# A change to a kernel

A Trainium2 kernel in Tile. Each change is traced through the code before it is run; then its result is given, and at the end why.

## The reference

~~~python
import numpy as np
def setup_inputs():
    batch, seq, hidden, n_experts, expert_hidden = 16, 512, 512, 8, 2048
    return {
        "x": np.random.randn(batch, seq, hidden).astype(np.float32),
        "router_logits": np.random.randn(batch, seq, n_experts).astype(np.float32),
        "expert_weights": np.random.randn(n_experts, hidden, expert_hidden).astype(np.float32),
    }
def reference(x: np.ndarray, router_logits: np.ndarray,
              expert_weights: np.ndarray) -> np.ndarray:
    logits_max = np.max(router_logits, axis=-1, keepdims=True)
    probs = np.exp(router_logits - logits_max)
    probs = probs / np.sum(probs, axis=-1, keepdims=True)
    batch, seq, hidden = x.shape
    n_experts = expert_weights.shape[0]
    expert_hidden = expert_weights.shape[2]
    output = np.zeros((batch, seq, expert_hidden), dtype=np.float32)
    for e in range(n_experts):
        expert_out = np.matmul(x, expert_weights[e])
        output += probs[:, :, e:e+1] * expert_out
    return output.astype(np.float32)
import numpy as _np_drawn
_drawn = setup_inputs
def setup_inputs():
    _np_drawn.random.seed(117245765)
    return _drawn()
~~~

## The kernel

This version passes the check below. Parts that the changes do not touch are left out, as marked.

~~~python
from collections import deque
from contextlib import ExitStack, contextmanager
import concourse.bass as bass
import concourse.tile as tile
from concourse import bass_utils, mybir
from concourse.bass import ds, ts
from concourse._compat import with_exitstack
@with_exitstack
def kernel_body(
    ctx: ExitStack,
    tc: tile.TileContext,
    x: bass.AP,
    router_logits: bass.AP,
    expert_weights: bass.AP,
    out: bass.AP,
):
    nc = tc.nc
    P = 128
    f16 = mybir.dt.float16
    f32 = mybir.dt.float32
    ADD, SUB, MUL = mybir.AluOpType.add, mybir.AluOpType.subtract, mybir.AluOpType.mult
    AX = mybir.AxisListType.X
    B, S, H = x.shape
    E, _, EH = expert_weights.shape
    T = B * S
    C = H // P
    HE = E // 2
    NB = 512
    NH = EH // 2
    WARM = 10
    HQ = 256
    NHQ = T // HQ
    NI = NHQ // 2
# ... lines 34 to 36 left out
    dram = ctx.enter_context(tc.tile_pool(name="dram", bufs=1, space=bass.MemoryType.DRAM))
    wpool = ctx.enter_context(tc.tile_pool(name="wpool", bufs=15))
    zpool = ctx.enter_context(tc.tile_pool(name="zpool", bufs=8))
    spool = ctx.enter_context(tc.tile_pool(name="spool", bufs=3))
    xpool = ctx.enter_context(tc.tile_pool(name="xpool", bufs=10))
    hpool = ctx.enter_context(tc.tile_pool(name="hpool", bufs=12))
    cpool = ctx.enter_context(tc.tile_pool(name="cpool", bufs=1))
    K8 = 2 * C
    BLOCKS = ((0, 0), (1, 0), (0, 1), (1, 1))
    def x_tile():
        return xpool.tile([P, C, HQ], f16, name="xs", tag="x")
    def d_tile():
        return spool.tile([P, K8, HP], f16, name="d", tag="d")
    def h_tile(shape, dtype):
        return hpool.tile(shape, dtype, name="h", tag="h")
    def half():
        return h_tile([P, NB], f32)
    tiny = cpool.tile([P, 1], f32, name="tiny")
    nc.vector.memset(tiny, 0.0)
    nc.scalar.activation(out=tiny, in_=tiny, func=mybir.ActivationFunctionType.Exp)
    with tc.tile_pool(name="psum0", bufs=1, space=bass.MemoryType.PSUM) as psum0:
        zero = h_tile([P, NB], f16)
        nc.vector.memset(zero, 0.0)
        every = psum0.tile([P, 8, NB], f32, name="every")
        for i in range(WARM):
            nc.tensor.matmul(every[:, i % 8, :], zero[:, 0:P], zero, start=True, stop=True)
    psum = ctx.enter_context(tc.tile_pool(name="psum", bufs=6, space=bass.MemoryType.PSUM))
    last = {}
    ordered = [False]
    def note(i):
        last[i.ins.engine] = i.ins
        if ordered[0]:
            tc.keep_in_program_order(i)
    def dve(i):
        last[i.ins.engine] = i.ins
        tc.keep_in_program_order(i)
    act = dve
    def tt(o, a, b, op):
        dve(nc.vector.tensor_tensor(out=o, in0=a, in1=b, op=op))
    @contextmanager
    def behind():
        with ExitStack() as stack:
            for i in list(last.values()):
                stack.enter_context(tc.issue_after(i))
            yield
    def sp(o, i):
        note(nc.sync.dma_start(out=o, in_=i))
    def pool(o, i, **how):
        note(nc.gpsimd.dma_start(out=o, in_=i, **how))
    def bank():
        return psum.tile([P, NB], f32, name="ps", tag="ps")
    def bank2():
        return psum.tile([P, NB], f32, name="pt", tag="pt", bufs=2)
    def mm(ps, z, w, start, stop):
        note(nc.tensor.matmul(ps, z, w, start=start, stop=stop, skip_group_check=True))
    stored = {}
    def new_w():
        return wpool.tile([P, K8, NB], f16, name="w", tag="w")
    def new_u():
        return zpool.tile([P, K8, HQ], f16, name="u", tag="u", bufs=1)
    def new_z():
        return zpool.tile([P, K8, HQ], f16, name="z", tag="z")
    def cast_w(q, kn, e, t, parts=1):
        k, n = kn
        for c in range(0, C, C // parts):
            pool(t[:, ds(c, C // parts), :],
                 expert_weights[(q // 10 - 1) * HE + 2 * k + e, ds(c * P, C * P // parts),
                                ds((q % 10 - 1) * NH + n * NB, NB)].rearrange("(c p) n -> p c n", p=P))
    def cast_block(q, kn, t=None, parts=1):
        t = new_w() if t is None else t
        for e in range(2):
            cast_w(q, kn, e, t[:, ds(e * C, C), :], parts if e == 0 else 1)
        return t
    def kept_w(what, kn):
        if (what, kn) not in stored:
            stored[what, kn] = dram.tile([P, K8, NB], f16, name="wd")
        return stored[what, kn]
    def fetch_w(what, kn):
        t = new_w()
        note(nc.scalar.dma_start(out=t, in_=stored[what, kn]))
        return t
    def inner_sums(b, t7=None):
        w = {1: b[0, 0], 2: b[1, 0], 3: b[1, 1], 7: t7 or b[0, 1]}
        def step(p, x, y, rows):
            if p not in w:
                w[p] = new_w()
            tt(w[p][:, rows], x[:, rows], y[:, rows], SUB)
        every = ds(0, K8)
        return w, {5: lambda rows=every: step(5, b[0, 1], b[0, 0], rows),
                   6: lambda rows=every: step(6, b[1, 1], w[5], rows),
                   4: lambda rows=every: step(4, b[1, 0], w[6], rows),
                   7: lambda rows=every: step(7, b[1, 1], b[0, 1], rows)}
    def third_sums(w):
        t = new_w().rearrange("p (s c) (h n) -> p s c h n", s=2, h=2)
        t = {5: t[:, 0, :, 0], 6: t[:, 0, :, 1], 7: t[:, 1, :, 0], 4: t[:, 1, :, 1]}
        b = w.rearrange("p (k c) (h n) -> p k c h n", k=2, h=2)
        tt(t[5], b[:, 0, :, 1], b[:, 0, :, 0], SUB)
        tt(t[6], b[:, 1, :, 1], t[5], SUB)
        tt(t[7], b[:, 1, :, 1], b[:, 0, :, 1], SUB)
        tt(t[4], b[:, 1, :, 0], t[6], SUB)
        return {**t, 1: b[:, 0, :, 0], 2: b[:, 1, :, 0], 3: b[:, 1, :, 1]}
    def softmax(lg, J, pf):
        mx = h_tile([P, J], f32)
        dve(nc.vector.tensor_reduce(out=mx, in_=lg, axis=AX, op=mybir.AluOpType.max))
        tt(lg, lg, mx.unsqueeze(2).to_broadcast([P, J, E]), SUB)
        nc.scalar.activation(out=lg, in_=lg, func=mybir.ActivationFunctionType.Exp)
        sm = h_tile([P, J], f32)
        dve(nc.vector.tensor_reduce(out=sm, in_=lg, axis=AX, op=ADD))
        dve(nc.vector.reciprocal(out=sm, in_=sm))
        n = pf.shape[1]
        tt(pf, lg.rearrange("p j e -> p e j")[:, 0:n], sm.unsqueeze(1).to_broadcast([P, n, J]), MUL)
        return pf
# ... lines 149 to 151 left out
    ROWS = ("(p j) h -> p j h", "(j p) h -> p j h")
    def cast_x(j):
        pool(xs0[:, ds(j, 2), :], x_f[ds(j * HQ, HQ), :].rearrange(ROWS[j // 4], p=P))
    def load_lg0(t):
        rows = lg_f.rearrange("(q h) e -> q h e", h=2 * HQ)[ds(2 * t, 2), 0:HQ]
        tile_ = lg0[t].rearrange("p (q j) e -> p q j e", j=2)
        if t == 0:
            sp(tile_, rows.rearrange("q (p j) e -> p q j e", p=P))
        else:
            for q in range(2):
                sp(tile_[:, q], rows[q].rearrange("(j p) e -> p j e", p=P))
    keep5 = cpool.tile([P, HQ], f32, name="keep5")
# ... lines 164 to 167 left out
    ident = cpool.tile([P, P], f16, name="ident")
# ... lines 169 to 178 left out
    def early_p(t):
        if t == 0:
            return softmax(lg0[t], 4, cpool.tile([P, HE, 4], f16, name="ph0"))
        pf = softmax(lg0[t], 4, cpool.tile([P, HE, 4], f32, name="pf0"))
        odd = pf.rearrange("p e (q j) -> p e q j", j=2)[:, :, :, 1]
        tt(odd[:, 0:2], odd[:, 0:2], odd[:, 2:4], ADD)
        ph = cpool.tile([P, HE, 4], f16, name="ph1")
        dve(nc.vector.tensor_copy(ph, pf))
        return ph
    def diag(p):
        d = h_tile([P, 4, P], f16)
        tt(d, ident.unsqueeze(1).to_broadcast([P, 4, P]), p.to_broadcast([P, 4, P]), MUL)
        return d
    def evacuate(o, ps, i):
        if i % 2:
            act(nc.scalar.copy(o, ps))
        else:
            dve(nc.vector.tensor_copy(o, ps))
    z0 = [zpool.tile([P, HE, C, P], f16, name="z", tag="z") for j in range(4)]
    ph0 = [early_p(0)]
    def diag_e(e):
        return diag(ph0[0][:, e].unsqueeze(2))
    def early_z0(e, d):
        for j in range(4):
            ps = bank()
            for c in range(C):
                mm(ps[:, ds(c * P, P)], xs0[:, j, ds(c * P, P)], d[:, j], c == 0, c == C - 1)
            evacuate(z0[j][:, e], ps.rearrange("p (c t) -> p c t", c=C), j)
    ones = cpool.tile([P, P], f16, name="ones")
    nc.vector.memset(ones, 1.0)
    xp1 = [[xpool.tile([P, C, HQ], f16, name=name, tag="x") for name in ("xT", "pT")] for t in range(2)]
    def diag_j(j):
        return diag(ph0[1][:, :, ds(j % 4, 1)])
    def early_xp1(j, d):
        t, rows = j // 2 - 2, ds(j % 2 * P, P)
        ps = (bank, bank2)[j % 2]()
        for c in range(C):
            mm(ps[:, ds(c * P, P)], xs0[:, j, ds(c * P, P)], ident, c == 0, c == C - 1)
        evacuate(xp1[t][0][:, :, rows], ps.rearrange("p (c t) -> p c t", c=C), 0)
        ps = (bank, bank2)[j % 2]()
        mm(ps, ones, d.rearrange("p e t -> p (e t)"), True, True)
        evacuate(xp1[t][1][:, :, rows], ps.rearrange("p (e t) -> p e t", e=HE), 1)
    R = 4
    J = HQ // R
    p_dram = dram.tile([NHQ, 3 * HE, HQ], f16, name="p_dram")
    lg_v = lg_f.rearrange("(h r j) e -> r h j e", r=R, j=J)
    lg_all = h_tile([P, J, E], f32)
    def load_logits():
        dve(nc.vector.memset(lg_all[:, 0, 0:1], 0.0))
        dve(nc.vector.memset(lg0[1][:, 0, 0:1], 0.0))
        load_lg0(1)
        for r in range(R):
            sp(lg_all[ds(r * NHQ, NHQ)], lg_v[r])
# ... lines 232 to 244 left out
    kept = [dram.tile([2, HQ, NB], f32, name=f"kept_{i}") for i in range(NI)]
# ... lines 246 to 279 left out
    SLOT = 1.73
    STEPS = (1, 5, 6, 2, 7, 3, 4)
    HP = HQ // 2
    LAG, LATE, LATE_TWOS = 0.3, 2.6, 1.6
# ... lines 284 to 286 left out
        def __init__(self, cost, make):
            self.cost, self.make, self.done = cost, make, False
        def run(self):
            self.done = True
            clock["dve"] += self.cost
            self.make()
    def flush(task):
        while task is not None and not task.done:
            queue.popleft().run()
    def need(task):
        if task is not None and not task.done:
            flush(task)
            clock["pe"] = max(clock["pe"], clock["dve"])
    def later(cost, make, first=False):
        t = Task(cost, make)
        (queue.appendleft if first else queue.append)(t)
        return t
    def in_halves(make, first=False):
        if first:
            t = later(1.22, lambda: make(1), True)
            later(1.22, lambda: make(0), True)
            return t
        later(1.22, lambda: make(0))
        return later(1.22, lambda: make(1))
    def slack(slot=SLOT, lag=LAG, late=None):
        clock["dve"] = max(clock["dve"], clock["pe"])
        clock["pe"] += slot
        while queue and clock["dve"] < (clock["pe"] - lag if late is None else clock["pe"] + late - queue[0].cost):
            queue.popleft().run()
    def evacuated(cost=0.69):
        clock["dve"] = max(clock["dve"], clock["pe"]) + cost
    x_dram = {}
    class XBlock:
        by_hook = False
        def __init__(self, h, tile_=None):
            self.h, self.t, self.xs, self.new = h, tile_, None, tile_ is not None
        def begin(self):
            if self.t is None and self.h in x_dram:
                self.t = xpool.tile([P, C, HQ], f16, name="xT", tag="x")
                sp(self.t, x_dram[self.h])
            elif self.t is None:
                self.xs = xpool.tile([P, HQ // P, H], f16, name="xs", tag="x")
                pool(self.xs, x_f[ds(self.h * HQ, HQ), :].rearrange("(j p) h -> p j h", p=P))
        def finish(self):
            if self.xs is not None:
                self.t = xpool.tile([P, C, HQ], f16, name="xT", tag="x")
                for j in range(HQ // P):
                    note(nc.sync.dma_start_transpose(out=self.t[:, :, ds(j * P, P)], in_=self.xs[:, j, :]))
                self.xs, self.new = None, True
        def store(self):
            if self.new:
                x_dram[self.h] = dram.tile([P, C, HQ], f16, name=f"x_{self.h}")
                sp(x_dram[self.h], self.t)
                self.new = False
    class PBlock:
        by_hook = False
        def __init__(self, h, first, tile_=None):
            self.h, self.first, self.t = h, first, tile_
        def begin(self):
            if self.t is None:
                self.t = xpool.tile([P, HE, HQ], f16, name="pT", tag="x")
                sp(self.t, p_dram[self.h, ds(self.first, HE), :].partition_broadcast(P))
        def finish(self):
            pass
        store = finish
    def times(z, k, xb, pb):
        tt(z.rearrange("p (e c) t -> p e c t", e=2), xb.t.unsqueeze(1).to_broadcast([P, 2, C, HQ]),
           pb.t[:, ds(2 * k, 2)].unsqueeze(2).to_broadcast([P, 2, C, HQ]), MUL)
    class Left:
        def __init__(self, xb, pb, less=None, of=None, kept=None, onto=None):
            self.xb, self.pb, self.less, self.of, self.kept, self.onto = xb, pb, less, of, kept, onto
            self.t, self.task, self.s2, self.i = [None, None], {}, None, None
            self.by_hook = False
        def half(self, k):
            need(self.task[k])
            return self.t[k]
# ... lines 363 to 381 left out
        def queue_make(self, k):
            cost = 1.22 + (2.45 if self.less is not None else 0) + (0 if not (self.of or self.kept or self.onto) else 1.23)
            self.task[k] = later(cost, lambda: self.make(k))
        def queue_s2(self):
            def make():
                self.s2 = d_tile()
                tt(self.s2, self.t[0][:, :, ds(HP, HP)], self.t[0][:, :, ds(0, HP)], SUB)
            self.task["s2"] = later(0.69, make)
        def queue_i(self):
            def make():
                self.i = new_z()
                two = "p k (h t) -> p h k t"
                tt(self.i.rearrange(two, h=2), self.t[1].rearrange(two, h=2),
                   self.s2.unsqueeze(1).to_broadcast([P, 2, K8, HP]), SUB)
            self.task["i"] = later(1.22, make)
        def op(self, p):
            need(self.task[{1: 0, 5: 0, 6: "s2", 2: 1, 4: 1, 3: "i", 7: "i"}[p]])
            if p == 6:
                return self.s2
            t, i = {1: (self.t[0], 0), 5: (self.t[0], 1), 2: (self.t[1], 0), 4: (self.t[1], 1),
                    3: (self.i, 0), 7: (self.i, 1)}[p]
            return t[:, :, ds(i * HP, HP)]
# ... lines 404 to 406 left out
        def __init__(self, q):
            self.q, self.t = q, None
        def begin(self):
            self.t = new_w().rearrange("p k (two t) -> p (k two) t", two=2)
            sp(self.t, z_dram[self.q])
        def finish(self):
            pass
        def half(self, k):
            return self.t[:, ds(k * K8, K8), :]
        store = finish
    class ZHalves:
        def __init__(self, q):
            self.q, self.t = q, {}
        def begin(self, k):
            self.t[k] = new_z()
            sp(self.t[k], z_dram[self.q][:, ds(k * K8, K8), :])
        def half(self, k):
            return self.t[k]
    class LoadedLeft(Left):
        def __init__(self, xb, pb, kept, sources):
            super().__init__(xb, pb, kept=kept)
            self.sources = sources
        def load(self, k):
            self.t[k] = new_z()
            sp(self.t[k], self.sources[k])
        def queue_make(self, k):
            if k in self.sources:
                self.task[k] = None
            else:
                super().queue_make(k)
    class ZHalf:
        def __init__(self, q, place):
            self.q, self.place, self.t = q, place, None
        def begin(self):
            self.t = self.place()
            sp(self.t, z_dram[self.q][:, ds(K8, K8), :])
        def half(self, k):
            return self.t
    class Thirds:
        def __init__(self, a, b, weights, room=None, apart=True):
            self.a, self.b, self.weights, self.room, self.apart = a, b, weights, room, apart
            self.s, self.task = {}, {}
        def make(self, p):
            e0, e1 = ds(0, C), ds(C, C)
            a, b = self.a.t[0], self.b.t[0]
            if self.room is not None and p == 5:
                self.places = self.room()
            x, y, op = {5: (b[:, e0], b[:, e1], ADD), 6: (5, a[:, e0], SUB),
                        3: (a[:, e1], 6, SUB), 7: (a[:, e0], b[:, e0], SUB)}[p]
            o = h_tile([P, C, HQ], f16) if self.room is None else self.places[p]
            tt(o, *(self.s[v] if isinstance(v, int) else v for v in (x, y)), op)
            self.s[p] = o
# ... lines 459 to 471 left out
        def op(self, p, part):
            need(self.task[7])
            a, b = self.a.t[0], self.b.t[0]
            z = {1: a[:, 0:C], 2: a[:, C:K8], 4: b[:, C:K8]}.get(p)
            return (self.s[p] if z is None else z)[:, :, ds(part * HP, HP)]
    class Ones:
        def __init__(self, a, b, weights):
            self.a, self.b, self.weights, self.s, self.task = a, b, weights, {}, {}
        def make(self, p):
            e0, e1, rows = ds(0, C), ds(C, C), ds(0, HP)
            a, b = self.a.t[0], self.b.t[0]
            if p in (5, 3):
                self.place = x_tile().rearrange("p c (two t) -> p two c t", two=2)
            x, y, op = {5: (b[:, e0, rows], b[:, e1, rows], ADD), 6: (5, a[:, e0, rows], SUB),
                        3: (a[:, e1, rows], 6, SUB), 7: (a[:, e0, rows], b[:, e0, rows], SUB)}[p]
            o = self.place[:, 0 if p in (5, 3) else 1]
            tt(o, *(self.s[v] if isinstance(v, int) else v for v in (x, y)), op)
            self.s[p] = o
        def queue(self):
            for p in (5, 6, 3, 7):
                self.task[p] = later(0.42, lambda p=p: self.make(p))
        def op(self, r):
            need(self.task[7])
            if r in self.s:
                return self.s[r]
            left, e = {1: (self.a, 0), 2: (self.a, C), 4: (self.b, C)}[r]
            return left.t[0][:, ds(e, C), ds(0, HP)]
    class Right:
        def __init__(self, w=None, tasks=None):
            self.w, self.task = w, tasks or {}
        def build(self, b):
            self.w, sums = inner_sums(b)
            return sums
        def queue_sum(self, sums, p, first=False, halves=False):
            def make(*rows):
                flush(self.task.get({6: 5, 7: 5, 4: 6}.get(p)))
                sums[p](*rows)
            self.task[p] = in_halves(lambda e: make(ds(e * C, C)), first) if halves else later(2.29, make, first)
        def op(self, p):
            need(self.task.get(p))
            return self.w[p]
    class Twos:
        def __init__(self, a, b, weights):
            self.a, self.b, self.weights, self.s, self.task = a, b, weights, {}, None
        def make(self):
            e0, e1 = ds(0, C), ds(C, C)
            a, b = (left.t[1][:, :, ds(0, HP)] for left in (self.a, self.b))
            t = new_z().rearrange("p (s c) (two t) -> p s c two t", s=2, two=2)
            for i, (p, x, y, op) in enumerate(((5, b[:, e0], b[:, e1], ADD), (6, 5, a[:, e0], SUB),
                                               (3, a[:, e1], 6, SUB), (7, a[:, e0], b[:, e0], SUB))):
                self.s[p] = t[:, i // 2, :, i % 2]
                tt(self.s[p], *(self.s[v] if isinstance(v, int) else v for v in (x, y)), op)
        def queue(self):
            self.task = later(1.68, self.make)
        def op(self, r):
            need(self.task)
            if r in self.s:
                return self.s[r]
            left = self.b if r == 4 else self.a
            return left.op(2)[:, ds(0 if r == 1 else C, C), :]
    TN = {2: (0, 0), 3: (0, 1), 4: (1, 0), 7: (1, 1)}
    class Product:
        def __init__(self, right, left, sink, base=None, steps=STEPS):
            self.right, self.left, self.sink, self.base, self.steps = right, left, sink, base, steps
            self.loads, self.banks, self.o = [], {}, {}
            self.apart = self.two = False
        def step(self, p, place=None):
            b = "q" if p in (5, 3) else "b" if p == 2 else "x"
            if p in (1, 5):
                self.banks[b] = place or (bank if p == 1 else bank2)()
            z, w = self.left.op(p), self.right.op(p)
            for k in range(K8):
                mm(self.banks[b], z[:, k, :], w[:, k, :], p in (1, 5) and k == 0, k == K8 - 1)
        def post(self, p):
            x, q, b = (self.banks.get(n) for n in "xqb")
            if self.base is not None:
                self.post_on_base(p, x, q, b)
            else:
                self.post_alone(p, x, q, b)
            if p in TN:
                self.sink(TN[p], self.o[TN[p]])
# ... lines 553 to 587 left out
    KEPT_Z = 14
    ORDER_7 = (14, 0, 2, 4, 6, 8, 10, 12)
    ND = 7
    ON_BASE = 14
    WITH_KEPT = (5, 1, 7, 9)
    def out_rows(q, odd, cols, tn):
        t, n = tn
        return out_f[ds((2 * q + odd) * HQ + t * HP, HP), ds(cols * NH + n * NB, NB)]
    def to_out(q, odd, cols, **how):
        return lambda tn, o: pool(out_rows(q, odd, cols, tn), o, **how)
    class Base:
        def __init__(self, source):
            self.source, self.t = source, {}
        def fetch(self, tn):
            self.t[tn] = half()
            sp(self.t[tn], self.source(tn))
        def __call__(self, tn):
            return self.t[tn]
    INNER = ((0, 0), (1, 1), (0, 1), (1, 0))
    stages = []
    hooks, late, wait_for = {}, {}, {}
    def at(stage, slot, make):
        hooks.setdefault((stage, slot), []).append(make)
    def add(*products):
        stages.append(products)
        return len(stages) - 1
    right = {r: Right() for r in (2, 5, 6, 7, 4, 3)}
    right[1] = Right(w, {p: Task(2.29, sums[p]) for p in (6, 7, 4)})
    lefts, xs, ps_, bases = {}, {}, {}, {}
    def xblock(h):
        if h not in xs:
            xs[h] = XBlock(h)
        return xs[h]
    def left_of(r, q, fresh=True):
        a, b = 2 * q, 2 * q + 1
        if r == 1:
            pt = PBlock(a, P1, xp1[q - 2][1] if q in (2, 3) else None)
            if q in (2, 3):
                xs[a] = XBlock(a, xp1[q - 2][0])
            return Left(xblock(a), pt), [xblock(a), pt]
        if r == 2:
            pt = PBlock(a, P2)
            return Left(xblock(a), pt), [xblock(a), pt]
        if r == 7:
            pt = PBlock(b, P2)
            if q >= KEPT_Z:
                return Left(xblock(b), pt, kept=lefts[6, q]), [xblock(b), pt]
            return Left(xblock(b), pt, onto=ZHalves(q)), [xblock(b), pt]
        if r == 4:
            return Left(lefts[7, q].xb, lefts[7, q].pb), []
        if r == 5:
            pt = PBlock(b, PQ)
            return Left(xblock(b), pt), [xblock(b), pt]
        if r == 6:
            pt = PBlock(a, P1)
            return Left(xblock(a), pt, of=lefts[5, q]), [xblock(a), pt]
        if r == 3 and (q, 0) in EARLY:
            sources = {k: operand3[q, k] for k in range(2) if (q, k) in EARLY}
            if len(sources) == 2:
                return LoadedLeft(None, None, None, sources), []
            pa = PBlock(a, P2)
            return LoadedLeft(xblock(a), pa, ZHalf(q, z_places[q]), sources), [xblock(a), pa]
        if r == 3 and q < KEPT_Z:
            pt, kept_z = PBlock(a, P2), ZBlock(q)
            return Left(xblock(a), pt, kept=kept_z), [xblock(a), pt, kept_z]
        pa, pb = PBlock(a, PQ), PBlock(b, PQ)
        return Left(xblock(a), pa, (xblock(b), pb)), [xblock(a), pa, xblock(b), pb]
    def kept_rows(q):
        return lambda tn: kept[q][tn[1], ds(tn[0] * HP, HP), :]
    def product(r, q, **how):
        left, loads = left_of(r, q)
        lefts[r, q] = left
        p = None
        if r == 1:
            def sink(tn, o):
                pool(kept_rows(q)(tn), o)
            p = Product(right[1], left, sink)
        elif r == 2:
            if q >= ON_BASE or q in WITH_KEPT:
                bases[2, q] = Base(kept_rows(q))
            p = Product(right[2], left, to_out(q, 0, 0), bases.get((2, q)))
        elif r == 5:
            bases[6, q] = m1 = Base(kept_rows(q))
            m1.task = {}
            p = Product(right[5], left, to_out(q, 1, 0))
        elif r == 6:
            m1 = bases[6, q]
            def base(tn):
                need(m1.task[tn])
                return m1.t[tn]
            p = Product(right[6], left, to_out(q, 0, 1), base)
        elif r == 7:
            base = products[6, q].o.__getitem__
            if q < KEPT_Z:
                base = bases[7, q] = Base(lambda tn: out_rows(q, 0, 1, tn))
            p = Product(right[7], left, to_out(q, 1, 1), base)
        elif r == 4:
            p = Product(right[4], left, to_out(q, 1, 0, accum_op=ADD), products[7, q].o.__getitem__)
        else:
            p = Product(right[3], left, to_out(q, 0, 1, accum_op=ADD), **how)
        p.loads = loads
        products[r, q] = p
        return p
    products = {}
    EARLY = {(5, 0): (5, 3), (5, 1): (6, 3), (8, 0): (8, 3), (10, 0): (10, 9)}
    operand3 = {what: dram.tile([P, K8, HQ], f16, name="operand3") for what in EARLY}
    z_room = []
    def z_place(i):
        def place():
            if i == 0:
                z_room.append(new_w().rearrange("p k (two t) -> p (k two) t", two=2))
            return z_room[0][:, ds(i * K8, K8), :]
        return place
    z_places = {q: z_place(i) for i, q in enumerate((8, 10))}
    def start_loads(stage):
        if stage < len(stages):
            for p in stages[stage]:
                for load in p.loads:
                    if not load.by_hook:
                        load.begin()
    def finish_loads(stage):
        if stage < len(stages):
            for p in stages[stage]:
                for load in p.loads:
                    load.finish()
    def store_loads(stage):
        if stage < len(stages):
            for p in stages[stage]:
                for load in p.loads:
                    load.store()
    def queue_left(left):
        if not left.task and not left.by_hook:
            left.queue_make(0)
            left.queue_s2()
            left.queue_make(1)
    thirds = {}
    def by_thirds(stage):
        some = stages[stage]
        left = thirds[stage]
        cols = [ds(i * HQ, HQ) for i in range(2)]
        place, keep = {}, {}
        def at_once(what):
            if what not in place:
                t = place[what] = (bank2 if what[0] == "x" else bank)()
                if what[0] in "gh":
                    some["gh".index(what[0])].banks["x" if what[1] == 1 else "q"] = t
            return place[what]
        slot = 0
        for n, (p, r) in enumerate(((1, 1), (5, 1), (1, 5), (1, 6), (5, 6), (5, 5), (1, 2),
                                    (1, 7), (5, 7), (1, 3), (1, 4), (5, 2), (5, 3), (5, 4))):
            if n in (0, 4, 7, 11):
                for make in hooks.get((stage, slot), ()):
                    make()
                slot += 1
                if slot == 2 and stage not in wait_for:
                    queue_lefts(stage + 1)
                if slot == 2 and stage not in late:
                    start_loads(stage + 2)
            x = at_once(("x", p))[:, cols[0]]
            q = at_once("q")[:, cols[p // 5]] if n > 1 else None
            g = at_once(("g", p))
            if r == 1:
                if left.apart and p == 1:
                    kept_ = zpool.tile([P, 2, NB], f32, name="z", tag="z")
                    keep = {1: kept_[:, 0], 5: kept_[:, 1]}
                elif not left.apart:
                    keep[p] = half()
            o = q if r in (5, 3) else g[:, cols[0]] if r == 2 else x
            z, w = left.op(r, p // 5), left.weights[p][r]
            for c in range(C):
                mm(o, z[:, c, :], w[:, c, :], (r == 1 or (p, r) == (1, 5)) and c == 0, c == C - 1)
            slack(0.4375, LAG if n < 6 else 1.3)
            if r == 1:
                act(nc.scalar.copy(g[:, cols[0]], x))
            elif r == 5:
                act(nc.scalar.copy(keep[p][:, cols[1]], q))
            elif r == 6:
                act(nc.scalar.copy(keep[p][:, cols[0]], x))
            elif r == 7:
                evacuated(0.42)
                tt(at_once(("h", p))[:, cols[1]], x, keep[p][:, cols[1]], ADD)
            elif r == 3:
                evacuated(0.42)
                tt(g[:, cols[1]], q, keep[p][:, cols[0]], ADD)
                if p == 1:
                    some[0].post(1)
                elif some[1].base is not None:
                    some[1].post(1)
            elif r == 4:
                act(nc.scalar.copy(place["h", p][:, cols[0]], x))
                if p == 1 and some[1].base is None:
                    some[1].post(1)
        for product in some:
            product.post(5)
        return 4
    twos = {}
    def by_twos(stage):
        some, of = stages[stage], twos[stage]
# ... lines 786 to 812 left out
        def end(i, of):
            o = some[i].o[0, 0]
            evacuated()
            tt(o, of, o, ADD)
            some[i].sink((0, 0), o)
        def full(i, p):
            some[i].step(p)
            slack(late=LATE_TWOS)
            some[i].post(p)
        for slot, todo in enumerate((((1,), (0, 6)), ((5,), (6,)), ((1, 6),), ((2,), (7,), (3,)), ((0, 7),), ((4,), (1, 7))), 4):
# ... lines 823 to 833 left out
        some, of = stages[stage], ones_[stage]
# ... lines 835 to 850 left out
            elif r == 6:
                keep.append(half()[:, c0])
                act(nc.scalar.copy(keep[0], x[:, c0]))
            elif r == 7:
                evacuated(0.42)
                tt(h[:, c1], x[:, c0], keep5, ADD)
            elif r == 3:
                evacuated(0.42)
                tt(g[:, c1], q[:, c1], keep[0], ADD)
                some[0].post(1)
            elif r == 4:
                act(nc.scalar.copy(h[:, c0], x[:, c0]))
                some[1].post(1)
        def full(i, p):
            some[i].step(p, (qa, qb)[i])
            slack(late=LATE if p != 5 else None)
            some[i].post(p)
        for slot, todo in enumerate((((1,), (5,)), ((0, 5),), ((6,), (2,), (3,), (7,)), ((1, 5),),
                                     ((4,), (0, 6)), ((0, 2),), ((1, 6),), ((1, 2),))):
            for make in hooks.get((stage, slot), ()):
                make()
            if slot == 1:
                queue_lefts(stage + 1)
            if slot == 5:
                store_loads(stage + 1)
            if slot == 7:
                finish_loads(stage + 2)
            for what in todo:
                (small if len(what) == 1 else full)(*what)
        return 8
    def queue_lefts(stage):
        if stage in thirds:
            if not thirds[stage].task:
                thirds[stage].queue(k7 <= stage < k3)
        elif stage < len(stages):
            for p in stages[stage]:
                queue_left(p.left)
    def run(stage):
        some = stages[stage]
        if stage in twos:
            twos[stage].queue()
        for p in some:
            p.left.queue_i()
        n = by_thirds(stage) if stage in thirds else by_ones(stage) if stage in ones_ else 0
        if stage in twos:
            n = by_twos(stage)
        for i in range(n // 2, len(some[0].steps)):
            for p in some:
                for make in hooks.get((stage, n), ()):
                    make()
                p.step(p.steps[i])
                slack(late=LATE if len(some) == 2 and 4 <= n < 12 else None)
                p.post(p.steps[i])
                n += 1
                if n == wait_for.get(stage, 1):
                    queue_lefts(stage + 1)
                if n == late.get(stage, 1):
                    start_loads(stage + 2)
                if n == 5:
                    store_loads(stage + 1)
                if n == 7:
                    finish_loads(stage + 2)
    def fetch_at(stage, slot, base, *tns):
        for tn in tns:
            at(stage, slot, lambda tn=tn: base.fetch(tn))
    for q in range(2, 16, 2):
        add(product(1, q), product(1, q + 1))
    xs.clear()
    for q in (2, 4, 0, 6, 8, 10, 12, 14):
        add(product(2, q), product(2, q + 1))
    for q in (*WITH_KEPT, *range(ON_BASE, 16)):
        k = next(i for i, some in enumerate(stages) if products.get((2, q)) in some)
        for slot, tn in zip((8, 10, 12) if q >= ON_BASE else (10, 12, 13), INNER):
            fetch_at(k - 1, slot, bases[2, q], tn)
        fetch_at(k, 3, bases[2, q], INNER[3])
    xs.clear()
    k5 = add(product(5, 0), product(5, 1))
    add(product(6, 0))
    for q in range(1, 15):
        add(product(6, q), product(5, q + 1))
    k6 = add(product(6, 15))
    xs.clear()
    k7 = k6 + 1
    for q in ORDER_7:
        add(product(7, q), product(7, q + 1))
        add(product(4, q), product(4, q + 1))
    xs.clear()
    k3 = add(product(3, 5))
    for q in ((8, 10), (0, 1), (2, 3), (4, 14), (6, 7), (9, 11), (12, 13)):
        add(*(product(3, i) for i in q))
    end = add(product(3, 15))
    for stage in range(k7, k3, 2):
        late[stage] = 11
    late[k3 - 1] = 8
    def claim(of, tn):
        of[tn] = half()
    at(k6 - 1, 7, lambda: claim(products[5, 15].o, (1, 0)))
    def joined(q, tn):
        m1 = bases[6, q]
        m1.task[tn] = later(0.69, lambda: tt(m1.t[tn], m1.t[tn], products[5, q].o[tn], SUB), True)
    for q in range(16):
        k = k5 + 1 + q
        duo = len(stages[k - 1]) == 2
        for slot, tn in zip((2, 4, 6, 8) if duo else (1, 2, 3, 4), INNER):
            fetch_at(k - 1, slot, bases[6, q], tn)
        for tn, where in zip(INNER, ((k - 1, 12), (k - 1, 13), (k - 1, 13), (k, 3)) if duo
                             else ((k - 1, 5), (k - 1, 6), (k - 1, 6), (k, 3))):
            at(*where, lambda q=q, tn=tn: joined(q, tn))
    at(k6 - 1, 8, lambda: queue_left(lefts[7, 14]))
    def queue_halves(q, k, stage):
        for i in range(2):
            lefts[7, q + i].queue_make(k)
        if k == 0:
            if stage in ones_:
                ones_[stage].queue()
            for i in range(2):
                lefts[7, q + i].queue_s2()
    for n, q in enumerate(ORDER_7[1:], 1):
        stage = k7 + 2 * n
        for i in range(2):
            lefts[7, q + i].by_hook = True
            for slot, tn in zip((7, 9, 12, 16), INNER):
                fetch_at(stage - 1 + (slot + i) // 14, (slot + i) % 14, bases[7, q + i], tn)
            for where, k in (((stage - 2, 12 + i), 0), ((stage - 1, 4), 1)):
                at(*where, lambda q=q + i, k=k: lefts[7, q].onto.begin(k))
        for slot, k in ((5, 0), (11, 1)):
            at(stage - 1, slot, lambda q=q, k=k, stage=stage: queue_halves(q, k, stage))
    def wedge(kn, e):
        t = new_w()
        a, b = t[:, ds(0, C), :], t[:, ds(C, C), :]
        rows = ds(e * C, C)
        own = b11[kn][:, rows, :]
        def casts():
            cast_w(12, kn, e, a)
            cast_w(22, kn, e, b)
        def send(what, u):
            pool(kept_w(what, kn)[:, rows, :], u)
        def t3():
            u = new_u().rearrange("p (c two) t -> p c (two t)", two=2)
            tt(u, b, a, SUB)
            send("t3", u)
        def in_place():
            tt(own, own, a, SUB)
        def t2():
            send("b22", b)
            tt(a, b, own, ADD)
            send("t2", a)
        return casts, [t3, in_place, t2]
    def wedge_at(stage, slot, kn, e, then):
        made = []
        def begin():
            casts, made_ = wedge(kn, e)
            casts()
            made.extend(made_)
        def go_on():
            for make in made:
                later(1.22, make)
        at(stage, slot, begin)
        at(*then, go_on)
    b21, t2 = {}, {}
    def cast21(kn):
        b21[kn] = cast_block(21, kn)
    for kn, where in zip(((0, 0), (0, 1), (1, 1), (1, 0)), ((1, 8), (3, 2), (5, 0), (5, 9))):
        at(*where, lambda kn=kn: cast21(kn))
    def sums_at(stage, slot, r, of, ps, first=False):
        def go():
            if right[r].w is None:
                right[r].sums = right[r].build(of)
            for p in ps:
                right[r].queue_sum(right[r].sums, p, first, r == 7)
        at(stage, slot, go)
    sums_at(ND - 1, 5, 2, b21, (5,))
    sums_at(ND - 1, 7, 2, b21, (6,))
    sums_at(ND - 1, 9, 2, b21, (7,))
    sums_at(ND - 1, 12, 2, b21, (4,))
    ODD = 0, 1
    for i, (kn, e) in enumerate((kn, e) for kn in (ODD, (0, 0), (1, 1), (1, 0)) for e in range(2)):
        stage = ND + i - 2 if kn != ODD else 2 + 2 * i
        wedge_at(stage, 2, kn, e, (stage + 1, 0))
    def fetch_at_w(stage, slot, of, what, kn):
        at(stage, slot, lambda: of.__setitem__(kn, fetch_w(what, kn)))
    ORDER = ((0, 0), (0, 1), (1, 1), (1, 0))
    made = {}
    def cast_odd(q):
        made[q] = cast_block(q, ODD)
    def odd_t4():
        def make():
            tt(made[21], made[21], t2[ODD], SUB)
            pool(kept_w("t4", ODD), made.pop(21))
        later(2.29, make)
    def sums_in_place(part, b, r, cost):
        def one(p, o, x, y):
            def make():
                tt(o, x, y, SUB)
                part(p, o)
            return later(cost, make)
        one(5, b[0, 0], b[0, 1], b[0, 0])
        one(7, b[0, 1], b[1, 1], b[0, 1])
        one(6, b[1, 1], b[1, 1], b[0, 0])
        return one(4, b[1, 0], b[1, 0], b[1, 1])
# ... lines 1051 to 1054 left out
    for stage, slot, p in ((last2 - 2, 8, 5), (last2 - 1, 6, 6), (last2 - 1, 10, 7), (last2, 1, 4)):
# ... lines 1056 to 1060 left out
    def slots_after(stage, slot, n):
        slot += n
        while slot >= 7 * len(stages[stage]):
            slot -= 7 * len(stages[stage])
            stage += 1
        return stage, slot
    def part_of(what, kn, chunks):
        return kept_w(what, kn)[:, chunks, :]
# ... lines 1069 to 1072 left out
            def begin(b=b, j=j, chunks=chunks):
                flush(last_part[0])
                t = new_w()
                for i, kn in enumerate(ORDER):
                    b[kn] = t[:, ds(2 * i, 2), :]
                    load(b[kn], kn, j, chunks)
            def go_on(b=b, chunks=chunks):
                for kn in b:
                    if kn != ODD:
                        between(b[kn], kn, chunks)
            def end(b=b, chunks=chunks):
                last_part[0] = sums_in_place(lambda p, o: pool(part_of((r, p), (0, 0), chunks), o), b, r, 0.69)
            at(*slots_after(stage, slot, j * every), begin)
            if between is not None:
                at(*slots_after(stage, slot, j * every + when[0]), go_on)
            at(*slots_after(stage, slot, j * every + when[-1]), end)
    def cast_part(q):
        def load(t, kn, j, chunks):
            k, n = kn
            pool(t, expert_weights[(q // 10 - 1) * HE + 2 * k + j // 2, ds(j % 2 * 2 * P, 2 * P),
                                   ds((q % 10 - 1) * NH + n * NB, NB)].rearrange("(c p) n -> p c n", p=P))
        return load
    def load_part(what):
        def load(t, kn, j, chunks):
            pool(t, part_of(what, kn, chunks))
        return load
    def load_p4(t, kn, j, chunks):
        (load_part("t4") if kn == ODD else cast_part(21))(t, kn, j, chunks)
    def less_t2(t, kn, chunks):
        def make():
            tt(t, t, t2[kn][:, chunks, :], SUB)
            pool(part_of("t4", kn, chunks), t)
        later(0.69, make)
    by_parts(k5 + 2, 4, 38, 4, load_p4, less_t2, (9, 20))
    RAW = {1: (0, 0), 2: (1, 0), 3: (1, 1)}
    def turnover(stage, place, r, raw, every=3):
        right[r].w = {}
        def fetch(p):
            if p in RAW:
                right[r].w[p] = fetch_w(raw, RAW[p])
            else:
                right[r].w[p] = fetch_w((r, p), (0, 0))
        for i, p in enumerate(STEPS):
            at(*slots_after(stage, place + 1, every * i), lambda p=p: fetch(p))
    t3, ahead = {}, {}
    def begin_ahead():
        ahead[5] = fetch_w("t3", ODD)
    def ahead_part(e):
        ahead[e] = new_u().rearrange("p (c two) t -> p c (two t)", two=2)
        note(nc.scalar.dma_start(out=ahead[e], in_=part_of("t3", (0, 0), ds(e * C, C))))
    def ahead_sum(e):
        o = ahead[5][:, ds(e * C, C), :]
        right[7].task[5] = later(1.22, lambda: tt(o, o, ahead[e], SUB))
    at(k6 - 3, 1, begin_ahead)
    for e, load, go in ((0, (k6 - 3, 2), (k6 - 3, 9)), (1, (k6 - 3, 13), (k6 - 2, 6))):
        at(*load, lambda e=e: ahead_part(e))
        at(*go, lambda e=e: ahead_sum(e))
    for slot, kn in zip((2, 3, 4, 8), ((0, 0), (1, 0), (1, 1), ODD)):
        fetch_at_w(k6 - 1, slot, t3, "t3", kn)
    def build_7():
        right[7].sums = right[7].build(t3)
        right[7].w[5] = ahead[5]
    at(k6 - 1, 9, build_7)
    for stage, slot, p in ((k6 - 1, 11, 6), (k6, 4, 7)):
        sums_at(stage, slot, 7, t3, (p,), p == 6)
    sums_at(k7, 6, 7, t3, (4,), True)
    turnover(k6, 0, 4, "t4")
    def turnover_in_place(r, raw, loads, sums):
        w = right[r].w = {}
        def fetch(p):
            w[p] = fetch_w(raw, RAW.get(p, (0, 1)))
        def make(p):
            if p != 5:
                w[p] = new_w()
            if p == 5:
                flush(right[r].task[7])
            x, y = {7: (3, 5), 5: (5, 1), 6: (3, 5), 4: (2, 6)}[p]
            tt(w[p], w[x], w[y], SUB)
        for p, where in loads:
            at(*where, lambda p=p: fetch(p))
        for p, where in sums:
            def go(p=p):
                right[r].task[p] = later(2.29, lambda: make(p), True)
            at(*where, go)
    turnover_in_place(3, "b22", ((1, (k3 - 2, 4)), (5, (k3 - 2, 6)), (3, (k3 - 2, 9)), (2, (k3 - 2, 13))),
                      ((7, (k3 - 1, 8)), (5, (k3 - 1, 8)), (6, (k3 - 1, 11)), (4, (k3, 3))))
    for q in range(KEPT_Z):
        z_dram[q] = dram.tile([P, 2 * K8, HQ], f16, name=f"z_{q}")
        def keep_z(k, q=q):
            sp(z_dram[q][:, ds(k * K8, K8), :], lefts[6, q].t[k])
        k, half_way = k5 + 1 + q, 7 * len(stages[k5 + q]) * 9 // 14
        at(k - 1, half_way, lambda keep_z=keep_z: keep_z(0))
        at(k, 5, lambda keep_z=keep_z: keep_z(1))
    def load_z(q):
        load = products[3, q].loads[-1]
        load.by_hook = True
        return load.begin
    for stage, slot, q, k in ((k3 - 1, 2, 5, 0), (k3 - 1, 5, 5, 1), (k3 - 1, 7, 8, 0), (k3 - 1, 9, 10, 0),
                              (k3 - 1, 10, 8, 1), (k3 - 1, 12, 10, 1)):
        left = lefts[3, q]
        at(stage, slot, (lambda k=k, left=left: left.load(k)) if (q, k) in EARLY else left.kept.begin)
    at(k3, 0, load_z(0))
    at(k3, 3, load_z(1))
    early_p = {}
    def early_begin(what):
        q, k = what
        early_p[what] = PBlock(2 * q, P2, h_tile([P, 2, HQ], f16))
        sp(early_p[what].t, p_dram[2 * q, ds(P2 + 2 * k, 2), :].partition_broadcast(P))
    def early_make(what):
        q, k = what
        of = lefts[6, q]
        flush(of.task[k])
        u = new_u()
        times(u, 0, of.xb, early_p[what])
        tt(u, u, of.t[k], SUB)
        sp(operand3[what], u)
    for what, (stage, slot) in EARLY.items():
        at(*slots_after(k5 + stage - 1, slot, 7), lambda what=what: early_begin(what))
        at(k5 + stage, slot, lambda what=what: later(2.45, lambda: early_make(what), True))
    third2, third3 = {}, {}
    def third_at(stage, slot, of, r, p):
        def make():
            of[p] = third_sums(right[r].w[p])
        at(stage, slot, lambda: later(2.76, make))
    third_at(1, 5, third, 1, 2)
    for stage in range(2, ND - 1):
        twos[stage] = Twos(*(p.left for p in stages[stage]), third)
        for p in stages[stage]:
            p.two = True
    third_at(ND, 5, third2, 2, 1)
    third_at(ND, 7, third2, 2, 5)
    third_at(k3 - 2, 12, third3, 3, 1)
    third_at(k3 - 1, 9, third3, 3, 5)
    wait_for[k3 - 1] = 9
    wait_for[k3] = 1
    third4 = {}
    def third_places():
        t = new_w().rearrange("p (s c) (h n) -> p s c h n", s=2, h=2)
        small = [t[:, i // 2, :, i % 2] for i in range(4)] + [x_tile() for i in range(2)]
        for p in (1, 5):
            w = right[4].w[p].rearrange("p (k c) (h n) -> p k c h n", k=2, h=2)
            b = {kn: w[:, kn[0], :, kn[1]] for kn in BLOCKS}
            third4[p] = {1: b[0, 0], 2: b[1, 0], 3: b[1, 1], 7: b[0, 1]}
            for r in (5, 6, 4):
                third4[p][r] = small.pop(0)
    def third_sum(p, r):
        def make():
            t = third4[p]
            x, y = {5: (7, 1), 6: (3, 5), 4: (2, 6), 7: (3, 7)}[r]
            tt(t[r], t[x], t[y], SUB)
        later(0.69, make)
    at(k7, 6, third_places)
    for i, r in enumerate((5, 6, 4)):
        for j, p in enumerate((1, 5)):
            at(k7, 8 + 2 * i + j, lambda p=p, r=r: third_sum(p, r))
    for p in (1, 5):
        at(k7 + 1, 6, lambda p=p: third_sum(p, 7))
    ones7 = {}
    def ones_sum(r):
        def make():
            w = right[7].w[1].rearrange("p (k c) (h n) -> p k c h n", k=2, h=2)
            b = {kn: w[:, kn[0], :, kn[1]] for kn in BLOCKS}
            if r == 5:
                ones7.update({1: b[0, 0], 2: b[1, 0], 3: b[1, 1], 7: b[0, 1]})
            if r != 7:
                ones7[r] = d_tile().rearrange("p (c two) t -> p c (two t)", two=2) if r == 4 else x_tile()
            x, y = {5: (7, 1), 6: (3, 5), 4: (2, 6), 7: (3, 7)}[r]
            tt(ones7[r], ones7[x], ones7[y], SUB)
        later(0.69, make)
    ONES = k7 + 6
    for r, where in zip((5, 6, 4, 7), ((ONES - 4, 9), (ONES - 4, 10), (ONES - 2, 9), (ONES - 2, 10))):
        at(*where, lambda r=r: ones_sum(r))
    for stage in range(ONES, k3, 2):
        ones_[stage] = Ones(*(p.left for p in stages[stage]), ones7)
    def add_kept(q, n, t):
        pool(out_f[ds(2 * q * HQ + t * HP, HP), ds(n * NB, NB)], kept[q][n, ds(t * HP, HP), :], accum_op=ADD)
    for n, q in enumerate(q for q in range(ON_BASE) if q not in WITH_KEPT):
        for i in range(4):
            where = (k7 + 2, 18 * n + 4.5 * i) if n < 8 else (k3 + 5, 14 * (n - 8) + 3.5 * i)
            at(*slots_after(where[0], 0, int(where[1])), lambda q=q, i=i: add_kept(q, i // 2, i % 2))
    finish = products[3, 15]
    finish.base = Base(lambda tn: out_rows(15, 0, 1, tn))
    finish.sink = lambda tn, o: sp(out_rows(15, 0, 1, tn), o)
    for slot, tn in zip((6, 8, 10, 12), INNER):
        fetch_at(end - 1, slot, finish.base, tn)
# ... lines 1258 to 1260 left out
    def step_at_end(p, step=finish.step):
        if p not in cols:
            return step(p)
        z, w, c = finish.left.op(2), finish.right.op(2), cols[p]
        for k in range(K8):
            mm(ends[p][:, c], z[:, k, :], w[:, k, c], False, k == K8 - 1)
# ... lines 1267 to 1284 left out
    for stage in range(1, ND):
        thirds[stage] = Thirds(*(p.left for p in stages[stage]), third)
    for stage in range(ND + 1, last2):
        thirds[stage] = Thirds(*(p.left for p in stages[stage]), third2)
    def room_w():
        t = new_w().rearrange("p (s c) (two t) -> p s c two t", s=2, two=2)
        return {p: t[:, i // 2, :, i % 2] for i, p in enumerate((5, 6, 3, 7))}
    def room_u():
        u = new_u()
        return {5: u[:, ds(0, C)], 6: u[:, ds(C, C)], 3: x_tile(), 7: x_tile()}
    for stage in range(k7 + 3, k3, 2):
        thirds[stage] = Thirds(*(p.left for p in stages[stage]), third4, room_u, False)
    for stage in range(k3 + 1, end):
        thirds[stage] = Thirds(*(p.left for p in stages[stage]), third3, room_w, False)
    need_first = [right[1].task[p] for p in (6, 7, 4)]
# ... lines 1300 to 1312 left out
_INS = ['x', 'router_logits', 'expert_weights']
_OUTS = [((16, 512, 2048), 'float32')]
def kernel(**inputs):
# ... lines 1316 to 1322 left out
    for name in _INS:
# ... lines 1324 to 1327 left out
        args.append(nc.dram_tensor(f"in_{name}_dram", a.shape, _mybir.dt.from_np(a.dtype), kind="ExternalInput").ap())
    for i, (shape, dtype) in enumerate(_OUTS):
        dt = _mybir.dt.from_np(_np.dtype(dtype))
        args.append(nc.dram_tensor(f"out_{i}_dram", shape, dt, kind="ExternalOutput").ap())
# ... lines 1332 to 1337 left out
~~~

## The check

Each version is built for the chip and then run in the instruction-level simulator with its race detector on. The run must end, and the outputs must be finite and agree with the reference within bounds. A version can fail by a data race, a semaphore race, a deadlock, NaN or inf, wrong values, a read of memory that it has not written, or a refusal by the build. The simulator fills memory that was never written with NaN and refuses most reads of bytes that still belong to an earlier tile. Tile gives a tile its slot at its first write; tiles of one tag take their slots in the order in which the code first writes them, while other ready work may be reordered; a deadlock over slots is found when the kernel is built.

## Change 1, to the kernel above

~~~diff
--- before.py
+++ after.py
@@ -689,7 +689,7 @@
         products[r, q] = p
         return p
     products = {}
-    EARLY = {(5, 0): (5, 3), (5, 1): (6, 3), (8, 0): (8, 3), (10, 0): (10, 9)}
+    EARLY = {(13, 0): (13, 3), (13, 1): (14, 3), (8, 0): (8, 3), (10, 0): (10, 9)}
     operand3 = {what: dram.tile([P, K8, HQ], f16, name="operand3") for what in EARLY}
     z_room = []
     def z_place(i):
@@ -935,8 +935,8 @@
         add(product(7, q), product(7, q + 1))
         add(product(4, q), product(4, q + 1))
     xs.clear()
-    k3 = add(product(3, 5))
-    for q in ((8, 10), (0, 1), (2, 3), (4, 14), (6, 7), (9, 11), (12, 13)):
+    k3 = add(product(3, 13))
+    for q in ((8, 10), (0, 1), (2, 3), (4, 14), (6, 7), (9, 11), (5, 12)):
         add(*(product(3, i) for i in q))
     end = add(product(3, 15))
     for stage in range(k7, k3, 2):
@@ -1167,7 +1167,7 @@
         load = products[3, q].loads[-1]
         load.by_hook = True
         return load.begin
-    for stage, slot, q, k in ((k3 - 1, 2, 5, 0), (k3 - 1, 5, 5, 1), (k3 - 1, 7, 8, 0), (k3 - 1, 9, 10, 0),
+    for stage, slot, q, k in ((k3 - 1, 2, 13, 0), (k3 - 1, 5, 13, 1), (k3 - 1, 7, 8, 0), (k3 - 1, 9, 10, 0),
                               (k3 - 1, 10, 8, 1), (k3 - 1, 12, 10, 1)):
         left = lefts[3, q]
         at(stage, slot, (lambda k=k, left=left: left.load(k)) if (q, k) in EARLY else left.kept.begin)
~~~

### Trace

1. The diff, in order.
 - Hunk 1: the `EARLY` keys for q=5 become (13,0) at (13,3) and (13,1) at (14,3). This touches the two `operand3` DRAM tiles, the `early_begin` tiles (hpool tag "h"), the `early_make` tile (zpool tag "u", `bufs=1`) and the DVE order.
 - Hunk 2: stage k3 holds product(3,13), and the last pair becomes (5,12). This touches the loads of `left_of(3, q)`.
 - Hunk 3: the hooks at (k3-1,2) and (k3-1,5) load halves 0 and 1 of q=13.

2. Stage numbers. k5 holds (5,0),(5,1); k5+1 holds (6,0); q=1..14 give k5+2..k5+15; k6 = k5+16 holds (6,15). So product(6,q) sits at k5+1+q, and (6,13) is at k5+14. `early_make((13,0))` is queued at (k5+13,3), and `early_make((13,1))` at (k5+14,3). In terms of k6 these are (k6-3,3) and (k6-2,3).

3. Do the inputs of `early_make` exist by then? `lefts[6,13].task[0]` is queued by `queue_lefts(stage + 1)` at n == 1 of stage k5+13, before slot 3, and `flush(of.task[k])` runs it. xblock(26) begins at n == 1 of k5+12 and is transposed at n == 7, before use. `early_begin` falls at `slots_after(k5+12, 3, 7)` = (k5+12,10) and then (k5+13,10), each ahead of its make. For k=1 the task was queued at the same n == 1, and `flush` covers it. The inputs are in order.

4. Who else holds tag "u" near there? `new_u` is `zpool.tile(..., tag="u", bufs=1)`, a single slot. The wedges use it in stages 3 to 13, while k5 = 7+8 = 15, so they are past apart from leftover tasks. `room_u` starts at k7+3. `ahead_part(e)` also takes `new_u()`, with loads at (k6-3,2) and (k6-3,13) and sums at (k6-3,9) and (k6-2,6). These are the same stages as the moved early work.

5. Trip e=0, by hand, in stage k6-3 (a duo stage, 14 slots).
 - Slot 2: `note(nc.scalar.dma_start(out=ahead[e], in_=...))` is the first write of ahead[0], which takes the one "u" slot.
 - Slot 3: `later(2.45, lambda: early_make(what), True)` puts the make at the head of the queue.
 - Slot 9: `later(1.22, lambda: tt(o, o, ahead[e], SUB))` is appended at the tail. This is the only reader of ahead[0].
 Can the reader be traced before the make? `queue.popleft()` serves the head in both `slack` and `flush`. The make has been at or near the head since slot 3, while the reader does not exist before slot 9 and goes in last. Any later `appendleft` only goes ahead of both. So `early_make` is always traced first.

6. What does `early_make` need? `u = new_u()` followed by `times(u, 0, ...)` is a DVE write whose slot can come only from the release of ahead[0]. That release depends on every accessor, so it depends on the `tt` of `ahead_sum(0)`. Both instructions pass through `dve`, which calls `tc.keep_in_program_order(i)`; the `tt` may therefore not be placed before `times`. The cycle is: `times` waits for the slot, the slot waits for the `tt`, and the `tt` stays behind `times` on DVE.

7. Could the scheduler give early's u the slot before ahead[0]? Tiles of one tag are first written in code order, and the scalar DMA at slot 2 precedes. Could a second buffer save it? `new_u` passes `bufs=1`. The cycle stands whatever the timing.

8. Did the earlier placement have it? (5,0) and (5,1) ran at k5+5 and k5+6, and (8,0), (10,0) at k5+8 and k5+10; none lies between an `ahead_part` and its sum in k5+13 or k5+14. The move is what creates the overlap.

9. Trip e=1 repeats it: ahead[1] is written at (k6-3,13), `early_make((13,1))` is queued at the head at (k6-2,3), and the reader is queued at (k6-2,6).

10. Remaining places. For q=13, `len(sources) == 2` gives `LoadedLeft(None, None, None, sources)`, whose `queue_make` sets the tasks to None. The hooks find (13,0) and (13,1) in `EARLY` and call `left.load(k)` on `operand3`. For q=5, `q < KEPT_Z` gives a `ZBlock(5)`, and `z_dram[5]` is written by `keep_z` for every q below 14. Product 3 accumulates onto column half 1, `add_kept` onto half 0, and q=5 remains in `WITH_KEPT`. The set of q is still complete: 13; 8,10; 0,1; 2,3; 4,14; 6,7; 9,11; 5,12; 15. No value fault shows here.

11. Weighing. The only fault found is the slot cycle of steps 5 to 7. It holds on every schedule and is met when the slots are allotted at build time, before any simulation. The left-out lines of `by_ones` and `by_parts` are not part of it. The forecast is a deadlock over the single "u" slot, found by the build.

Verdict before the run: it deadlocks (chance of passing: 3 in 100).

### Result

The version deadlocked.

~~~text
DeadlockException: Deadlock detected!
Tile u_6626 (needed by I-6627, InstTensorTensor from kernel.py::75) is waiting for a slot of tag 'u' (without tag= or offset=, a tile's tag is its name) of pool 'zpool' (bufs=1); all of that tag's slots are held by u_6590.
If the tiles on a line above must be live at the same time, raise bufs= for their tag or give some of them another tag.
  line 1332, in kernel: with _tile.TileContext(nc) as tc:
~~~

## Trying a fix

Steps 5 to 7, and step 9 for the second half, found this fault. The likely match is u_6626 as the tile of `early_make`, whose InstTensorTensor I-6627 is `times`, and u_6590 as an `ahead` tile in the one 'u' slot.

~~~diff
--- before.py
+++ after.py
@@ -690,5 +690,5 @@
         return p
     products = {}
-    EARLY = {(13, 0): (13, 3), (13, 1): (14, 3), (8, 0): (8, 3), (10, 0): (10, 9)}
+    EARLY = {(13, 0): (13, 9), (13, 1): (14, 9), (8, 0): (8, 3), (10, 0): (10, 9)}
     operand3 = {what: dram.tile([P, K8, HQ], f16, name="operand3") for what in EARLY}
     z_room = []
@@ -1119,4 +1119,6 @@
         ahead[5] = fetch_w("t3", ODD)
     def ahead_part(e):
+        for task in early_task.values():
+            flush(task)
         ahead[e] = new_u().rearrange("p (c two) t -> p c (two t)", two=2)
         note(nc.scalar.dma_start(out=ahead[e], in_=part_of("t3", (0, 0), ds(e * C, C))))
@@ -1174,5 +1176,5 @@
     at(k3, 0, load_z(0))
     at(k3, 3, load_z(1))
-    early_p = {}
+    early_p, early_task = {}, {}
     def early_begin(what):
         q, k = what
@@ -1183,4 +1185,5 @@
         of = lefts[6, q]
         flush(of.task[k])
+        flush(right[7].task.get(5))
         u = new_u()
         times(u, 0, of.xb, early_p[what])
@@ -1189,5 +1192,7 @@
     for what, (stage, slot) in EARLY.items():
         at(*slots_after(k5 + stage - 1, slot, 7), lambda what=what: early_begin(what))
-        at(k5 + stage, slot, lambda what=what: later(2.45, lambda: early_make(what), True))
+        def early_queue(what=what):
+            early_task[what] = later(2.45, lambda: early_make(what), True)
+        at(k5 + stage, slot, early_queue)
     third2, third3 = {}, {}
     def third_at(stage, slot, of, r, p):
~~~

Each early make now follows the queuing of its `ahead_sum` and flushes that sum before `new_u`; `ahead_part(1)` flushes the first make, so every holder of 'u' has its readers traced before the next. The 'h' windows become slots 2 to 9, as for (10, 0). The flush may pull next-stage makes forward, but after slot 4 four live 'z' tiles plus four fit eight slots. Left-out makes keep some doubt; passing is likelier than not. Chance of passing: 75 in 100.

The patched version passed the check.

The run confirms that the build now finds slots and that the values agree; the patched version was not run on a chip. The patch cures the fault; it gives up the slot-3 starts, and its flushes may trace earlier whatever tasks stand in the queue ahead of their target. "Each early make now follows the queuing of its `ahead_sum`" holds for q=13: (8, 0) and (10, 0) have none. The 'z' count guesses at left-out lines, and neither flush was tested alone.

## Why change 1 failed

The rule is Tile's: a slot is released only after its tile's last accessor. Where that accessor and the next tile's first write are held in program order on one engine, the accessor has to be traced first. Before the change, the early makes that used "u" were queued at k5 + 5, k5 + 6, k5 + 8 and k5 + 10, ahead of the first `ahead_part` at k6 - 3, so no early tile came between an ahead load and its reader.

On a chip. The build stops while the instructions are being ordered, so no program exists and nothing reaches a chip.

The trace in hindsight. The forecast was right, by the real cause. Steps 5 and 6 decided it. Step 3 is likely false where it says xblock(26) is "transposed at n == 7": after the earlier passes `begin` should find `self.h in x_dram` and load the block already transposed, so that `finish` does nothing; part of the storing rests on left-out lines, and the conclusion on inputs stands. The first run shows one slot cycle and did not reach the e=1 repeat of step 9. The value reasoning of step 10 was first run in the patched version, which passed.

To carry over. When work that takes a tile from a tag with few slots, above all `bufs=1`, is moved to another stage, list every other user of that tag there. Where an access to a holder and the first write of the tile that needs its slot are kept in program order on one engine, check that the access is traced first, counting head insertions into the task queue.
